# A change to a kernel

A Trainium2 kernel in raw Bass. Each change is traced through the code before it is run; then its result is given, and at the end why.

## The inputs

From the reference program:

~~~python
D_MODEL = 1024
BATCH = 1
SEQ = 1024
DEPTH = 1
DEC_BATCH = 8
DEC_SEQ = 1
PAST_LEN = 1024
PAGE_SIZE = 128
HEAD_DIM = 64
N_HEADS = 8
N_KV_HEADS = 2
GQA_GROUP = N_HEADS // N_KV_HEADS
WINDOW = 128
D_ATTN = N_HEADS * HEAD_DIM
D_KV = N_KV_HEADS * HEAD_DIM
D_LRU = 256
N_LRU_BLOCKS = 4
LRU_BLOCK = D_LRU // N_LRU_BLOCKS
LRU_CONV = 4
LRU_C = 8.0
D_SC = 256
SC_CONV = 3
D_MIX = D_ATTN + D_LRU + D_SC
D_IN = D_ATTN + 2 * D_KV + 2 * D_LRU + 3 * D_SC
D_FF = 2816
FFN_CONV = 3
EPS = 1e-6
kernel_name = "hymba_style_swa_rglru_shortconv_decoder_step"
_drawn_inputs = setup_inputs
def setup_inputs(seed: int = 0) -> dict:
    key = jax.random.key(seed)
    ks = jax.random.split(key, 32)
    nrm = jax.random.normal
    f32 = jnp.float32
    win = min(WINDOW, PAST_LEN)
    u = jax.random.uniform(ks[20], (DEPTH, D_LRU), f32, 0.9, 0.999)
    s = u ** (1.0 / LRU_C)
    lam = jnp.log(s) - jnp.log1p(-s)
    return {
        "x_prompt": nrm(ks[0], (BATCH, SEQ, D_MODEL), f32),
        "x_sample": nrm(ks[1], (DEC_BATCH, DEC_SEQ, D_MODEL), f32),
        "cache_k": nrm(ks[2], (DEPTH, DEC_BATCH, win, N_KV_HEADS, HEAD_DIM), f32),
        "cache_v": nrm(ks[3], (DEPTH, DEC_BATCH, win, N_KV_HEADS, HEAD_DIM), f32),
        "state_rglru": 0.5 * nrm(ks[4], (DEPTH, DEC_BATCH, D_LRU), f32),
        "state_lru_conv": 0.5 * nrm(ks[5], (DEPTH, DEC_BATCH, LRU_CONV - 1, D_LRU), f32),
        "state_sconv": 0.5 * nrm(ks[6], (DEPTH, DEC_BATCH, SC_CONV - 1, D_SC), f32),
        "state_ffn_conv": 0.5 * nrm(ks[7], (DEPTH, DEC_BATCH, FFN_CONV - 1, 2 * D_FF), f32),
        "g_mix": 1.0 + 0.02 * nrm(ks[8], (DEPTH, D_MODEL), f32),
        "w_in": nrm(ks[9], (DEPTH, D_MODEL, D_IN), f32) * D_MODEL ** -0.5,
        "sinks": 0.5 * nrm(ks[10], (DEPTH, N_HEADS), f32),
        "lru_conv_w": nrm(ks[11], (DEPTH, LRU_CONV, D_LRU), f32) * LRU_CONV ** -0.5,
        "lru_conv_b": 0.01 * nrm(ks[12], (DEPTH, D_LRU), f32),
        "lru_wa": nrm(ks[13], (DEPTH, N_LRU_BLOCKS, LRU_BLOCK, LRU_BLOCK), f32) * LRU_BLOCK ** -0.5,
        "lru_ba": 0.01 * nrm(ks[14], (DEPTH, D_LRU), f32),
        "lru_wi": nrm(ks[15], (DEPTH, N_LRU_BLOCKS, LRU_BLOCK, LRU_BLOCK), f32) * LRU_BLOCK ** -0.5,
        "lru_bi": 0.01 * nrm(ks[16], (DEPTH, D_LRU), f32),
        "lru_lambda": lam,
        "sc_conv_w": nrm(ks[17], (DEPTH, SC_CONV, D_SC), f32) * SC_CONV ** -0.5,
        "g_out": 1.0 + 0.02 * nrm(ks[18], (DEPTH, D_MIX), f32),
        "w_out": nrm(ks[19], (DEPTH, D_MIX, D_MODEL), f32) * D_MIX ** -0.5,
        "g_ffn": 1.0 + 0.02 * nrm(ks[21], (DEPTH, D_MODEL), f32),
        "w_up": nrm(ks[22], (DEPTH, D_MODEL, 2 * D_FF), f32) * D_MODEL ** -0.5,
        "ffn_conv_w": nrm(ks[23], (DEPTH, FFN_CONV, 2 * D_FF), f32) * FFN_CONV ** -0.5,
        "w_down": nrm(ks[24], (DEPTH, D_FF, D_MODEL), f32) * D_FF ** -0.5,
        "g_final": 1.0 + 0.02 * nrm(ks[25], (D_MODEL,), f32),
    }
def setup_inputs(seed=0):
    import zlib
    import numpy as np
    out = dict(_drawn_inputs(seed))
    spreads = {}
    factors = {'sinks': 8.0,
     'lru_ba': 8.0,
     'lru_bi': 8.0,
     'g_out': 29.919,
     'g_final': 21.907,
     'g_ffn': 7.19}
    for name, (base, spread) in spreads.items():
        noise = np.random.default_rng([zlib.crc32(name.encode()), seed]).standard_normal(out[name].shape)
        drawn = base * np.exp(spread * noise) if base else spread * noise
        out[name] = __import__('jax').numpy.asarray(drawn.astype(out[name].dtype))
    for name, factor in factors.items():
        out[name] = (out[name] * factor).astype(out[name].dtype)
    return out
~~~

## The kernel

This version passes the check below. Parts that the changes do not touch are left out, as marked.

~~~python
from contextlib import ExitStack
import numpy as np
import concourse.bass as bass
from concourse import mybir
F32 = mybir.dt.float32
F32R = mybir.dt.float32r
ALU = mybir.AluOpType
ACT = mybir.ActivationFunctionType
P = 128
D = 1024
KD = D // P
SEQ = 1024
NS = 8
T = SEQ + NS
NT = 3
TW = T // NT
LAST = TW - NS
HD = 64
G = 2
HG = 4
WIN = 128
NB = SEQ // WIN
# ... lines 23 to 29 left out
RAW, SPLIT = 3, 2
Z_SLOTS = 16
OUT_SLOT0 = Z_SLOTS
FFN_SLOT0 = OUT_SLOT0 + NT * KD
# ... lines 34 to 39 left out
FIRST_JOBS = tuple((s, t) for t in range(NT) for s in range(2))
FILL_JOB0 = NT * SC_SLOTS[0]
# ... lines 42 to 46 left out
UNITS = NB * G
FILLS = NT * 4 * KD // UNITS
# ... lines 49 to 51 left out
PER_SLOT = 6
# ... lines 53 to 56 left out
assert T % NT == 0 and TW % 2 == 0 and TW >= 256 and (PER_SLOT % RAW, PER_SLOT % SPLIT) == (0, 0)
def pe_tasks():
    after, order = {}, []
# ... lines 60 to 71 stand in the diff
        if i < 4:
            put(("step", i), ("sample", i), "V")
# ... lines 74 to 86 stand in the diff
        return FIRST_JOBS.index((s, NT - 1))
    if s < SB_SLOT0:
        return NT * (s + 1) - 1
    if s < Z_SLOTS:
        return OUT_JOB0 - 2 + s - SB_SLOT0
    if s < FFN_SLOT0:
        return OUT_JOB0 + s - OUT_SLOT0
    if s < FFN_SLOT0 + 2:
        return FFN_JOB0 + 4 + s - FFN_SLOT0
# ... lines 96 to 101 stand in the diff
    if j >= SB_JOB0:
        return SB_SLOT0 + (j - SB_JOB0) % 2, (j - SB_JOB0) // 2
    return divmod(j, NT)
def done_at(name):
    return TASK[name] + 1
def read_at(name):
    n = TASK[name]
    return sum(reader == ORDER[n][1] for _, reader in ORDER[: n + 1])
# ... lines 110 to 121 left out
def build(nc, dram, outs):
    ctx = ExitStack()
    with ctx:
        def sb(name, shape, dt=F32):
            return ctx.enter_context(nc.sbuf_tensor(name, shape, dt))
        def sem(name):
            return ctx.enter_context(nc.semaphore(name))
        x_sb = sb("x_sb", [P, KD, T])
        h_hi = sb("h_hi", [P, KD, T], F32R)
        h_lo = sb("h_lo", [P, KD, T], F32R)
        raw = [sb(f"raw{r}", [P, KD * P]) for r in range(RAW)]
        w_hi = [sb(f"w_hi{r}", [P, KD * P], F32R) for r in range(SPLIT)]
# ... lines 134 to 139 stand in the diff
        v_tok = zb[:, 5, 0:SEQ].rearrange("p (n d) -> p n d", n=NB)
        b_out = [zb[:, 6 + c, :] for c in range(2)]
        c_out = [zb[:, 8 + c, :] for c in range(2)]
        rstd = zb[:, 10, :]
# ... lines 144 to 150 left out
        sq_a = att[:, 0:HG * TW].rearrange("p (k t) -> p k t", k=HG)
        sq_c = att[:, HG * TW:6 * TW].rearrange("p (k t) -> p k t", k=2)
# ... lines 153 to 172 left out
        ones = sb("ones", [P, P])
        ident = sb("ident", [P, P])
        half = sb("half", [P, 2])
        eps = sb("eps", [P, 1])
# ... lines 177 to 194 left out
        XP = SEQ + 3 + 4 * NS
        XC = XP - 3
# ... lines 197 to 205 stand in the diff
        g_in = c_out
        y_c = [y_c0, vT]
# ... lines 208 to 224 left out
        psum = ctx.enter_context(nc.psum_tensor("psum", [P, 8 * 512], F32))
        job_ps = [psum[:, 512 * b:512 * b + TW] for b in range(3)]
        down_ps = [psum[:, 512 * (3 + b):512 * (3 + b) + TW] for b in range(4)]
        first_ps = job_ps + down_ps[0:3]
        gate_ps = down_ps[0:3]
# ... lines 230 to 235 stand in the diff
        x_back = [sem(f"x_back{m}") for m in range(KD)]
        const_landed = sem("const_landed")
# ... lines 238 to 244 left out
        w_hi_ready, w_lo_ready, w_lo2_ready = sem("w_hi_ready"), sem("w_lo_ready"), sem("w_lo2_ready")
        h_hi_ready, h_ready = sem("h_hi_ready"), sem("h_ready")
        job_done, job_read = sem("job_done"), sem("job_read")
        task_done, read_a, read_v = sem("task_done"), sem("read_a"), sem("read_v")
# ... lines 249 to 263 left out
        stage_ready, stored, kv_stored = sem("stage_ready"), sem("stored"), sem("kv_stored")
        def tile(t):
            return slice(t * TW, (t + 1) * TW)
        def f32(ap):
            return ap.bitcast(F32)
        block = ctx.enter_context(nc.Block())
        @block.sync
        def _(sp):
            w_dram = dram["w"]
            def load_slot(s, index, turn=None):
# ... lines 274 to 277 left out
                src = w_dram[index] if turn is None else w_dram[bass.ds(turn * PER_SLOT + index, 1)].rearrange("a p n -> (a p) n")
# ... lines 279 to 337 left out
            sp.wait_ge(kv_stored, 16 * 2)
            sp.wait_ge(stored, 16 * (7 + 4 * NT))
        @block.gpsimd
        def _(pool):
            link = Link(pool, p_link)
            nc.gpsimd.memset(ones[:, :], 1.0).then_inc(consts_made, 1)
            nc.gpsimd.memset(eps[:, :], EPS).then_inc(consts_made, 1)
# ... lines 345 to 348 left out
            link(nc.gpsimd.affine_select(out=half[:, 0:1], in_=half[:, 0:1], compare_op=ALU.is_gt, fill=0.0,
                                         base=HD, pattern=[[0, 1]], channel_multiplier=-1))
            nc.gpsimd.affine_select(out=half[:, 1:2], in_=half[:, 1:2], compare_op=ALU.is_ge, fill=0.0,
# ... lines 352 to 359 stand in the diff
            pool.wait_ge(sq_ready, NT)
            link(nc.gpsimd.memset(mask, 0.0))
            link(nc.gpsimd.affine_select(out=mask[:, 0:WIN], in_=mask[:, 0:WIN], compare_op=ALU.is_ge, fill=MASKED,
# ... lines 363 to 370 left out
            pool.wait_ge(w_lo_ready, N_SLOTS - 1)
            lo(N_SLOTS - 1)
        @block.scalar
        def _(act):
            link = Link(act, a_link)
# ... lines 376 to 383 stand in the diff
                    if c in DOWN_SLOTS:
# ... lines 385 to 396 stand in the diff
            nc.scalar.activation(small[:, 63:64], eps[:, 0:1], ACT.Copy)
            act.wait_ge(const_landed, 16)
            for t in range(NT):
                if t:
                    act.wait_ge(x_landed[t], 16)
                for k in range(KD):
                    if t == 0 and k % 2 == 0:
                        act.wait_ge(x0_landed[k // 2], 16)
                    nc.scalar.activation(h_hi[:, k, tile(t)], x_sb[:, k, tile(t)], ACT.Copy,
                                         scale=gain_mix[:, k:k + 1]).then_inc(h_hi_ready, 1)
# ... lines 407 to 414 left out
            root(("norm", "x", 0), rstd[:, tile(0)], D)
            hi(2)
            root(("norm", "x", 1), rstd[:, tile(1)], D)
            hi(3)
            root(("norm", "x", 2), rstd[:, tile(2)], D)
# ... lines 420 to 422 left out
            def sigmoids(c, w):
                for t in range(NT):
                    act.wait_ge(gates_done, 6 * c + 3 * w + t + 1)
                    nc.scalar.activation((r_a, i_g)[w][:, tile(t)], gate_ps[t], ACT.Sigmoid,
                                         bias=(lru_ba, lru_bi)[w][:, c:c + 1]).then_inc(gates_read, 1)
            def decays(c):
# ... lines 429 to 431 left out
                nc.scalar.activation(r_a, r_a, ACT.Exp, scale=neg_c8[:, c:c + 1]).then_inc(decay_ready, 1)
            def lru_sqrt(c):
                act.wait_ge(bx_ready, c + 1)
                nc.scalar.activation(conv_t[:, 0:T], conv_t[:, 0:T], ACT.Sqrt).then_inc(root_done, 1)
            def gelu(c):
                act.wait_ge(job_read, NT * (LG_SLOTS[c] + 1))
# ... lines 438 to 444 left out
            gelu(0)
# ... lines 446 to 455 stand in the diff
            hi(9)
            for t in range(NT):
                root(("norm", "B", t), rstd_b[:, tile(t)], 2 * P)
            hi(10)
            def exps(u):
                act.wait_ge(neg_max_ready, u + 1)
                b, low = u % 2, WIN if u < G else 0
                for c in range(HG):
                    nc.scalar.activation(probs[b][:, c, low:], probs[b][:, c, low:], ACT.Exp,
                                         bias=neg_max[b][:, c:c + 1], accum_out=sums[b][:, c:c + 1])
                nc.scalar.activation(sink_exp[b], sink_exp[b], ACT.Exp).then_inc(exp_done, 1)
            def probs_t_copy(u):
# ... lines 468 to 472 left out
                nc.scalar.activation(probs_t[:, 1, :], trans_ps[:, 1, :], ACT.Copy).then_inc(probs_t_ready, 1)
            for i in range(UNITS + 2):
# ... lines 475 to 484 left out
                if i % 4 == 0:
                    hi(11 + i // 4)
# ... lines 487 to 493 stand in the diff
                act.wait_ge(a_scaled, t + 1)
                act.wait_ge(job_done, SB_JOB0 + 2 * t + 2)
                for k in range(6):
                    ins = nc.scalar.activation(h_hi[:, k, tile(t)], zb[:, (k if k < 4 else k + 2), tile(t)], ACT.Copy)
                ins.then_inc(h_hi_ready, 1)
            def square_a(t):
                act.wait_ge(att_ready, UNITS)
                act.wait_ge(kv_stored, 16 * 2)
                if t > 1:
                    act.wait_ge(task_done, done_at(("norm", "A", t - 1)))
                square(q_sb[:, :, tile(t)], sq_a)
            def square_c(t):
                act.wait_ge(job_read, SB_JOB0 + 2 * t + 2)
# ... lines 507 to 509 left out
            def merged_c(t):
                act.wait_ge(cm_ready, t + 1)
                for k in range(2):
                    ins = nc.scalar.activation(h_hi[:, 6 + k, tile(t)], c_out[k][:, tile(t)], ACT.Copy)
                ins.then_inc(h_hi_ready, 1)
            def x2_hi(t, k0, k1):
                if k0 == 0:
                    act.wait_ge(job_done, OUT_JOB0 + KD * (t + 1))
                    if t:
                        act.wait_ge(task_done, done_at(("norm", "X", t - 1)))
                for k in range(k0, k1):
                    act.wait_ge(job_read, OUT_JOB0 + KD * t + k + 1)
                    nc.scalar.activation(h_hi[:, k, tile(t)], x_sb[:, k, tile(t)], ACT.Copy,
                                         scale=gain_ffn[:, k:k + 1]).then_inc(x2_hi_ready, 1)
                    if k > 2:
                        act.wait_ge(x2_added, (KD - 1) * t + k - 2)
# ... lines 526 to 554 stand in the diff
            def silu(n, i=None):
                act.wait_ge(conv_g_ready, n + 1 if i is None else i * 2 + (n + 1))
                nc.scalar.activation(y_g, y_g, ACT.Silu).then_inc(silu_done, 1)
            def split_act(n, downs, i=None):
                act.wait_ge(act_ready, n + 1 if i is None else i * 2 + (n + 1))
# ... lines 560 to 568 stand in the diff
            with act.Fori(0, LOOPS) as i:
                hi(LOOP_SLOT0 + 1, i)
                split_act(1, None, i)
                hi(LOOP_SLOT0 + 2, i)
# ... lines 573 to 587 left out
            def fin_root(t):
                act.wait_ge(fin_sum_done, KD * (t + 1))
                nc.scalar.activation(rstd[:, tile(t)], task_ps[:, 0:TW], ACT.Sqrt, bias=eps[:, 0:1],
                                     scale=1.0 / D).then_inc(fin_root_done, 1)
# ... lines 592 to 602 left out
        def _(dve):
            V = nc.vector
            link = Link(dve, v_link)
            def sq_tree(which, t, n, sq):
                dve.wait_ge(sq_ready, SQ_STEPS.index((which, t)) + 1)
                while n > 2:
                    n //= 2
                    link(V.tensor_tensor(sq[:, 0:n, :], sq[:, 0:n, :], sq[:, n:2 * n, :], ALU.add))
                V.tensor_tensor(sq[:, 0, :], sq[:, 0, :], sq[:, 1, :], ALU.add).then_inc(sq_sum_ready, 1)
            def reciprocal(name, dst):
                dve.wait_ge(read_a, read_at(name))
# ... lines 614 to 620 stand in the diff
            def x_split(t, ks):
                for k in ks:
                    dve.wait_ge(h_hi_ready, KD * t + k + 1)
                    V.scalar_tensor_tensor(out=h_lo[:, k, tile(t)], in0=x_sb[:, k, tile(t)],
                                           scalar=gain_mix[:, k:k + 1], in1=f32(h_hi[:, k, tile(t)]),
                                           op0=ALU.mult, op1=ALU.subtract).then_inc(h_ready, 1)
# ... lines 627 to 633 stand in the diff
                    V.tensor_tensor(dst[:, t * TW:SEQ], src[:, 0:LAST], scale[:, 0:LAST], ALU.mult)
                    V.tensor_tensor(sample_dst, src[:, LAST:], scale[:, LAST:], ALU.mult).then_inc(job_read, 1)
# ... lines 636 to 646 left out
            reciprocal(("norm", "x", 0), rstd[:, tile(0)])
# ... lines 648 to 654 left out
                reciprocal(("norm", "x", t), rstd[:, tile(t)])
# ... lines 656 to 675 left out
            def gate_input(c):
                dve.wait_ge(gates_read, 6 * c + 6)
                link(V.tensor_tensor(i_g, i_g, xc, ALU.mult))
            def lru_root(c):
                dve.wait_ge(decay_ready, c + 1)
                link(V.tensor_tensor(b_out[c], r_a, r_a, ALU.mult))
                V.scalar_tensor_tensor(out=conv_t[:, 0:T], in0=b_out[c], scalar=1.0, in1=conv_t[:, 0:T],
                                       op0=ALU.add, op1=ALU.mult).then_inc(bx_ready, 1)
            def lru_scan(c):
                dve.wait_ge(root_done, c + 1)
                link(V.tensor_tensor(i_g, i_g, conv_t[:, 0:T], ALU.mult))
                V.tensor_tensor_scan(b_out[c][:, 0:SEQ], r_a[:, 0:SEQ], i_g[:, 0:SEQ], 0.0, ALU.mult, ALU.add)
                link(V.tensor_tensor(b_out[c][:, SEQ:], r_a[:, SEQ:], h0[:, c, :], ALU.mult))
                link(V.tensor_tensor(b_out[c][:, SEQ:], b_out[c][:, SEQ:], i_g[:, SEQ:], ALU.add))
                link(V.tensor_copy(h_stage[:, c, :], b_out[c][:, SEQ - 1:]))
                dve.wait_ge(gelu_done, c + 1)
                V.tensor_tensor(b_out[c], b_out[c], g_in[c], ALU.mult).then_inc(b_ready, 1)
# ... lines 693 to 701 left out
            def sc_product(c, t):
                dve.wait_ge(job_read, NT * SU_SLOTS[c] + t + 1)
                n = TW if t < NT - 1 else LAST
                dst = pad3[:, 2 + t * TW:2 + t * TW + n]
# ... lines 706 to 710 left out
            def sc_conv(c):
                V.tensor_copy(sc_stage[:, c, 0:2], pad3[:, SEQ:SEQ + 2])
                stage = V.tensor_copy(sc_stage[:, c, 2:].rearrange("p (b k) -> p b k", b=NS), samples(pad3, 3)[:, :, 1:3])
                if c:
                    stage.then_inc(stage_ready, 1)
                    dve.wait_ge(kv_stored, 16 * 2)
                link(conv3(pad3, lambda k: sc_cw[:, c, k:k + 1], conv_t[:, 0:YC], y_c[c]))
# ... lines 718 to 723 stand in the diff
                dve.wait_ge(scores_done, u + 1)
# ... lines 725 to 735 left out
                V.tensor_tensor(sink_exp[b], sinks[:, g * HG:(g + 1) * HG], neg_max[b], ALU.add).then_inc(neg_max_ready, 1)
# ... lines 737 to 744 left out
            def att_evac(u):
                n, g = divmod(u, G)
                dve.wait_ge(task_done, done_at(("pv", u)))
                V.tensor_copy(q_sb[g * HD:(g + 1) * HD, :, n * WIN:(n + 1) * WIN],
                              task_ps[g * HD:(g + 1) * HD, :].rearrange("p (c q) -> p c q", c=HG)).then_inc(read_v, 1)
                dve.wait_ge(read_v, read_at(("pv", u)))
                dve.sem_inc(att_ready, 1)
            def bc(ap):
                return ap.unsqueeze(2).broadcast_to([ap.shape[0], NS, HG])
# ... lines 754 to 759 stand in the diff
                if k == 1:
                    link(V.tensor_scalar(s_sc[:, :, WIN], s_self, SCALE, None, ALU.mult))
                    V.tensor_scalar(s_sc[:, :, 0:WIN], task_ps[0:32, 0:2 * WIN].rearrange("p (g k) -> p g k", g=G),
                                    SCALE, None, ALU.mult).then_inc(read_v, 1)
                    dve.wait_ge(read_v, read_at(("sample", 1)))
# ... lines 765 to 785 left out
            for j in range(len(FIRST_JOBS), FILL_JOB0):
# ... lines 787 to 793 left out
                elif s in LG_SLOTS:
                    evac(j, g_in[LG_SLOTS.index(s)])
                elif s == V_SLOT:
                    evac(j, vT)
                else:
# ... lines 799 to 820 stand in the diff
            ins.then_inc(b_scaled, 1)
            def a_scale(t):
                reciprocal(("norm", "A", t), rstd_a[t])
                for k in range(HG):
                    ins = V.scalar_tensor_tensor(out=q_sb[:, k, tile(t)], in0=q_sb[:, k, tile(t)], scalar=gain_out[:, k:k + 1],
                                                 in1=rstd_a[t], op0=ALU.mult, op1=ALU.mult)
                ins.then_inc(a_scaled, 1)
# ... lines 828 to 839 left out
            def sb_evac(n):
                j = SB_JOB0 + n
                s, t = z_job(j)
                c = s - SB_SLOT0
                dve.wait_ge(job_done, j + 1)
                V.tensor_tensor(c_out[c][:, tile(t)], job_ps[j % 3], y_c[c][:, tile(t)], ALU.mult).then_inc(job_read, 1)
# ... lines 846 to 848 left out
            for i in range(UNITS + 2):
# ... lines 850 to 861 left out
                if i in FILL_END:
# ... lines 863 to 870 stand in the diff
                dve.wait_ge(h_hi_ready, X_SPLITS + 2 * t + 1)
                for k in range(k0, k1):
                    ins = V.tensor_tensor(h_lo[:, k, tile(t)], zb[:, (k if k < 4 else k + 2), tile(t)],
                                          f32(h_hi[:, k, tile(t)]), ALU.subtract)
                if k1 == 6:
                    ins.then_inc(h_ready, 1)
            def c_scale(t):
                reciprocal(("norm", "C", t), rstd_c[t])
                for c in range(2):
                    ins = V.scalar_tensor_tensor(out=c_out[c][:, tile(t)], in0=c_out[c][:, tile(t)],
                                                 scalar=gain_out[:, 6 + c:7 + c], in1=rstd_c[t],
                                                 op0=ALU.mult, op1=ALU.mult)
                ins.then_inc(cm_ready, 1)
# ... lines 884 to 890 left out
            def x2_lo(t, k0, k1):
                for k in range(k0, k1):
                    n = KD * t + k
                    dve.wait_ge(x2_hi_ready, n + 1)
                    V.scalar_tensor_tensor(out=h_lo[:, k, tile(t)], in0=x_sb[:, k, tile(t)],
                                           scalar=gain_ffn[:, k:k + 1], in1=f32(h_hi[:, k, tile(t)]),
                                           op0=ALU.mult, op1=ALU.subtract).then_inc(x2_ready, 1)
# ... lines 898 to 901 left out
                        V.tensor_tensor(x2_sum, x2_sum, x2_sq[k % 2], ALU.add).then_inc(x2_added, 1)
# ... lines 903 to 909 stand in the diff
                dve.wait_ge(job_done, OUT_JOB0 + j + 1)
# ... lines 911 to 949 stand in the diff
            def ffn_evac(job, t, pad, i, ps=None):
                dve.wait_ge(job_done, job + 1 if i is None else i * 12 + (job + 1))
                src, scale = job_ps[t] if ps is None else ps, rstd[:, tile(t)]
                if t < NT - 1:
                    V.tensor_tensor(pad[:, 2 + t * TW:2 + (t + 1) * TW], src, scale, ALU.mult).then_inc(job_read, 1)
                else:
                    V.tensor_tensor(pad[:, 2 + t * TW:2 + SEQ], src[:, 0:LAST], scale[:, 0:LAST], ALU.mult)
                    V.tensor_tensor(samples(pad, 3)[:, :, 2], src[:, LAST:], scale[:, LAST:], ALU.mult).then_inc(job_read, 1)
                    dve.wait_ge(job_read, job + 1 if i is None else i * 12 + (job + 1))
# ... lines 959 to 970 left out
            def up_half(n, i=None):
                link(ffn_conv(2 * n + 1, pad_u, yu_c, i))
                dve.wait_ge(silu_done, n + 1 if i is None else i * 2 + (n + 1))
                V.tensor_tensor(act_f, yg_c, yu_c, ALU.mult).then_inc(act_ready, 1)
            def act_rest(n, i=None):
                dve.wait_ge(act_hi_ready, n + 1 if i is None else i * 2 + (n + 1))
                V.tensor_tensor(act_lo[n % 2][:, :], act_f, f32(act_hi[n % 2][:, :]), ALU.subtract).then_inc(act_split, 1)
            def down_evac(d, i=None):
                half_, t, m = d // 12, d % 12 // 4, d % 4
                dve.wait_ge(down_done, d + 1 if i is None else i * 24 + (d + 1))
# ... lines 981 to 986 stand in the diff
            for f in range(len(FIRST_JOBS)):
                s, t = FIRST_JOBS[f]
# ... lines 989 to 999 stand in the diff
            ffn_evac(FFN_JOB0 + 7, 1, pad_g, None)
            ffn_evac(FFN_JOB0 + 8, 2, pad_g, None)
            gate_half(1)
            w_lo_ffn(LOOP_SLOT0)
# ... lines 1004 to 1091 left out
        def _(pe):
            mm = nc.tensor.matmul
            def passes(out, chunks):
                n = 3 * len(chunks)
                at = 0
                for wh, wl, xh, xl in chunks:
                    for a, b in ((wh, xh), (wh, xl), (wl, xh)):
                        ins = mm(out, a, b, start=(at == 0), stop=(at == n - 1))
                        at += 1
# ... lines 1101 to 1107 stand in the diff
                if i is None:
                    w_lo_wait(s, i)
                    pe.wait_ge(job_read, j - 5 if j in range(6, 9) or j in range(FFN_JOB0 + 6, FFN_JOB0 + 9) else j - 2)
                else:
                    w_lo_wait(s, i)
                    pe.wait_ge(job_read, i * 12 + (j - 2))
                return passes(job_ps[t], [(*wslot(s, k), h_hi[:, k, tile(t)], h_lo[:, k, tile(t)]) for k in range(KD)])
            def first_job(f, slot0, ready):
# ... lines 1116 to 1118 left out
                for k in range(KD):
                    if s == 0:
                        pe.wait_ge(ready, KD * t + k + 1)
                    wh, wl = wslot(slot0 + s, k)
# ... lines 1123 to 1126 left out
            def gates(c, w):
                pe.wait_ge(xc_ready, c + 1)
                if c == 0 and w == 0:
                    pe.wait_ge(gate_landed, 16 * 8)
                for t in range(NT):
                    n = 6 * c + 3 * w + t
                    if n >= NT:
                        pe.wait_ge(gates_read, n - NT + 1)
                    else:
                        pe.wait_ge(job_read, NT + t + 1)
                    col = (w * 2 + c) * P
                    mm(gate_ps[t], gate_w[:, col:col + P], xc[:, tile(t)], start=True, stop=True).then_inc(gates_done, 1)
            def fill(i, lo, hi):
                for chunk in range(FILLS * i + lo, FILLS * i + hi):
# ... lines 1141 to 1167 stand in the diff
                    if which == "X":
                        pe.wait_ge(x2_added, (KD - 1) * (t + 1))
                        total = x2_sum
                    else:
# ... lines 1172 to 1178 stand in the diff
                        ins = nc.tensor.transpose(task_ps[:, b * P:(b + 1) * P], vT[:, n * WIN:(n + 1) * WIN], ident[:, :])
                if kind == "pv":
# ... lines 1181 to 1185 left out
                    for s in blocks:
                        ins = mm(out, v_tok[:, n - 1 + s, g * HD:(g + 1) * HD], probs_t[:, s, :],
                                 start=(s == blocks[0]), stop=(s == 1))
                if kind == "sample":
                    sample(name[1]).then_inc(task_done, 1)
# ... lines 1191 to 1196 stand in the diff
                    for g in range(G):
                        rows = slice(g * HD, (g + 1) * HD)
# ... lines 1199 to 1241 left out
            for j in range(FILL_JOB0):
                if j < len(FIRST_JOBS):
# ... lines 1244 to 1260 stand in the diff
                    task(name)
                if i < UNITS:
                    fill(i, FILLS // 2, FILLS)
# ... lines 1264 to 1269 left out
            for j in range(NT * KD):
# ... lines 1271 to 1281 left out
                for k in range(KD):
                    if m == 0 and k == 6:
                        pe.wait_ge(h_ready, X_SPLITS + 2 * t + 2)
                    wh, wl = wslot(s, k)
# ... lines 1286 to 1351 left out
def kernel(**inputs):
# ... lines 1353 to 1356 left out
    cols = np.arange(2048)
# ... lines 1358 to 1411 left out
~~~

## The check

Each version is built for the chip and then run in the instruction-level simulator with its race detector on. The run must end, and the outputs must be finite and agree with the reference within bounds. A version can fail by a data race, a semaphore race, a deadlock, NaN or inf, wrong values, a read of memory that it has not written, or a refusal by the build. The simulator fills memory that was never written with NaN and refuses most reads of bytes that still belong to an earlier tile.

## Change 1, to the kernel above

~~~diff
--- before.py
+++ after.py
@@ -60,12 +60,12 @@
     def put(place, name, reader):
         after.setdefault(place, []).append(name)
         order.append((name, reader))
-    for t, j in enumerate((3, 5, 6)):
+    for t, j in enumerate((3, 5, 7)):
         put(j, ("norm", "x", t), "A")
     put(20, ("v", 0), "V")
     put(21, ("v", 1), "V")
     for t in range(NT):
-        put(25 + t, ("norm", "B", t), "A")
+        put(26 + t, ("norm", "B", t), "A")
     for i in range(UNITS + 2):
         if i >= 2:
             put(("step", i), ("pv", i - 2), "V")
@@ -74,13 +74,15 @@
         if i == 10:
             put(("step", i), ("norm", "A", 0), "A")
     put(SB_JOB0 + 2, ("norm", "C", 0), "A")
-    for o, name in ((1, "A1"), (3, "C1"), (8, "A2"), (10, "C2"), (18, "X0")):
+    for o, name in ((2, "A1"), (5, "C1"), (9, "A2"), (11, "C2"), (19, "X0")):
         put(OUT_JOB0 + o, ("norm", name[0], int(name[1])), "A")
     put(FFN_JOB0, ("norm", "X", 1), "A")
     put(FFN_JOB0 + 3, ("norm", "X", 2), "A")
     return after, order
 AFTER, ORDER = pe_tasks()
 TASK = {name: n for n, (name, _) in enumerate(ORDER)}
+SIDE = [name for name, _ in ORDER if name[0] == "sample" or name == ("norm", "A", 0)]
+MAIN = [name for name, _ in ORDER if name not in SIDE]
 SQ_STEPS = (("x", 0), ("x", 1), ("x", 2), ("B", 0), ("A", 0), ("C", 0), ("A", 1), ("C", 1), ("A", 2), ("C", 2))
 def last_job(s):
     if s < 2:
@@ -96,6 +98,14 @@
     if s < LOOP_SLOT0:
         return FFN_JOB0 + NT * (s - FFN_SLOT0 + 1) - 1
     return LOOP_JOB0 + 12 * LOOPS - 1
+def split_of(s):
+    if OUT_SLOT0 <= s < FFN_SLOT0:
+        return (2, 0, 1)[(s - OUT_SLOT0) % 3]
+    if FFN_SLOT0 <= s < FFN_SLOT0 + 2:
+        return 2 + s - FFN_SLOT0
+    return s % SPLIT
+def split_before(s):
+    return max((r for r in range(s) if split_of(r) == split_of(s)), default=None)
 def z_job(j):
     if j < len(FIRST_JOBS):
         return FIRST_JOBS[j]
@@ -134,6 +144,8 @@
         w_lo = [sb(f"w_lo{r}", [P, KD * P], F32R) for r in range(SPLIT)]
         act_hi = [sb(f"act_hi{r}", [P, T], F32R) for r in range(2)]
         act_lo = [sb(f"act_lo{r}", [P, T], F32R) for r in range(2)]
+        split_hi = w_hi + [a[:, 0:KD * P] for a in act_hi]
+        split_lo = w_lo + [a[:, 0:KD * P] for a in act_lo]
         zb = sb("zb", [P, 11, T])
         q_sb = zb[:, 0:HG, :]
         k_sb = zb[:, 4, :]
@@ -197,9 +209,8 @@
         x_pad, conv_t, xc, gates, vT, y_c0 = scratch(XP), scratch(XC), scratch(T), scratch(2 * T), scratch(T), scratch(T)
         r_a, i_g = gates[:, 0:T], gates[:, T:2 * T]
         sq_a0 = gates[:, 0:HG * TW].rearrange("p (k t) -> p k t", k=HG)
-        rstd_a0 = gates[:, HG * TW:(HG + 1) * TW]
         rstd_b = r_a
-        rstd_a = [rstd_a0] + [k_sb[:, t * TW:(t + 1) * TW] for t in range(1, NT)]
+        rstd_a = [k_sb[:, t * TW:(t + 1) * TW] for t in range(NT)]
         rstd_c = [zb[:, 5, t * TW:(t + 1) * TW] for t in range(NT)]
         gate_w = scratch(4 * P)
         mask = scratch(2 * WIN)
@@ -230,6 +241,7 @@
         score_ps = psum[:, 3 * 512:5 * 512].rearrange("p (c k) -> p c k", c=HG)
         trans_ps = psum[:, 5 * 512:7 * 512].rearrange("p (s q) -> p s q", s=2)
         task_ps = psum[:, 7 * 512:8 * 512]
+        side_ps = psum[:, 2 * 512:3 * 512]
         raw_landed = [sem(f"raw_landed{r}") for r in range(RAW)]
         x_landed = [sem(f"x_landed{t}") for t in range(NT)]
         x0_landed = [sem(f"x0_landed{p}") for p in range(4)]
@@ -352,8 +364,8 @@
                                     base=-HD, pattern=[[0, 1]], channel_multiplier=1).then_inc(consts_made, 1)
             def lo(s, width=KD * P):
                 pool.wait_ge(w_hi_ready, s + 1)
-                nc.gpsimd.tensor_tensor(w_lo[s % SPLIT][:, 0:width], raw[s % RAW][:, 0:width],
-                                        f32(w_hi[s % SPLIT][:, 0:width]), ALU.subtract).then_inc(w_lo_ready, 1)
+                nc.gpsimd.tensor_tensor(split_lo[split_of(s)][:, 0:width], raw[s % RAW][:, 0:width],
+                                        f32(split_hi[split_of(s)][:, 0:width]), ALU.subtract).then_inc(w_lo_ready, 1)
             pool.wait_ge(w_lo_ready, 2)
             lo(2)
             pool.wait_ge(h_ready, X_SPLITS)
@@ -376,8 +388,9 @@
             def hi(s, turn=None):
                 if turn is None:
                     act.wait_ge(raw_landed[s % RAW], 16 * (s // RAW + 1))
-                    if s >= SPLIT:
-                        act.wait_ge(job_done, last_job(s - SPLIT) + 1)
+                    before = split_before(s)
+                    if before is not None:
+                        act.wait_ge(job_done, last_job(before) + 1)
                 else:
                     act.wait_ge(raw_landed[s % RAW], turn * (16 * PER_SLOT // RAW) + 16 * (s // RAW + 1))
                     c = s - LOOP_SLOT0 - SPLIT
@@ -385,12 +398,12 @@
                         act.wait_ge(down_done, turn * 24 + 12 * (DOWN_SLOTS.index(c) + 1))
                     else:
                         act.wait_ge(job_done, turn * 12 + LOOP_JOB0 + JOBS_BY[c + 1])
-                nc.scalar.activation(w_hi[s % SPLIT][:, :], raw[s % RAW][:, :], ACT.Copy).then_inc(w_hi_ready, 1)
+                nc.scalar.activation(split_hi[split_of(s)][:, :], raw[s % RAW][:, :], ACT.Copy).then_inc(w_hi_ready, 1)
             def square(src, dst):
                 nc.scalar.activation(dst, src, ACT.Square).then_inc(sq_ready, 1)
             def root(name, dst, width):
                 act.wait_ge(task_done, done_at(name))
-                nc.scalar.activation(dst, task_ps[:, 0:TW], ACT.Sqrt, bias=eps[:, 0:1],
+                nc.scalar.activation(dst, (side_ps if name in SIDE else task_ps)[:, 0:TW], ACT.Sqrt, bias=eps[:, 0:1],
                                      scale=1.0 / width).then_inc(read_a, 1)
             act.dma_start(const[:, :], dram["const"]).then_inc(const_landed, 16)
             act.wait_ge(consts_made, 2)
@@ -446,10 +459,10 @@
             hi(6)
             hi(7)
             sigmoids(1, 0)
+            hi(8)
             sigmoids(1, 1)
             decays(1)
             lru_sqrt(1)
-            hi(8)
             gelu(1)
             act.wait_ge(b_ready, 2)
             square(zb[:, 6:8, :], sq_b)
@@ -487,7 +500,8 @@
                 if i == 8:
                     act.wait_ge(att_ready, 6)
                     square(q_sb[:, :, tile(0)], sq_a0)
-                if i == 11:
+                if i == UNITS:
+                    act.wait_ge(kv_stored, 16 * 2)
                     root(("norm", "A", 0), rstd_a[0], HG * P)
             def merged_ab(t):
                 act.wait_ge(b_scaled, 1)
@@ -526,29 +540,30 @@
                     nc.scalar.activation(x2_sq[k % 2] if k else x2_sum, x_sb[:, k, tile(t)],
                                          ACT.Square).then_inc(x2_sq_ready, 1)
             merged_ab(0)
+            hi(OUT_SLOT0)
             square_c(0)
             root(("norm", "C", 0), rstd_c[0], 2 * P)
+            hi(OUT_SLOT0 + 1)
             merged_c(0)
-            hi(OUT_SLOT0)
             for o in range(NT * KD):
-                hi(OUT_SLOT0 + o + 1)
+                if o + 2 < NT * KD + 3:
+                    hi(OUT_SLOT0 + o + 2)
                 if o in (0, 6):
                     square_a(1 + o // 6)
                 if o in (1, 7):
                     square_c(1 + o // 6)
-                if o in (1, 8):
-                    root(("norm", "A", 1 + o // 8), rstd_a[1 + o // 8], HG * P)
                 if o in (3, 10):
-                    root(("norm", "C", 1 + o // 10), rstd_c[1 + o // 10], 2 * P)
-                if o in (4, 11):
-                    merged_ab(1 + o // 11)
+                    root(("norm", "A", 1 + o // 10), rstd_a[1 + o // 10], HG * P)
+                if o in (5, 11):
+                    root(("norm", "C", 1 + o // 11), rstd_c[1 + o // 11], 2 * P)
                 if o in (5, 12):
-                    merged_c(1 + o // 12)
+                    merged_ab(1 + o // 12)
+                if o in (6, 13):
+                    merged_c(1 + o // 13)
                 if o in X2_AT:
                     x2_hi(*X2_AT[o])
-                if o == 18:
+                if o == 19:
                     root(("norm", "X", 0), rstd[:, tile(0)], D)
-            hi(FFN_SLOT0 + 1)
             root(("norm", "X", 1), rstd[:, tile(1)], D)
             x2_hi(2, 0, KD)
             root(("norm", "X", 2), rstd[:, tile(2)], D)
@@ -560,9 +575,9 @@
                 if downs is not None:
                     act.wait_ge(down_done, downs if i is None else i * 24 + downs)
                 nc.scalar.activation(act_hi[n % 2][:, :], act_f, ACT.Copy).then_inc(act_hi_ready, 1)
-            hi(FFN_SLOT0 + 2)
+            hi(FFN_SLOT0 + 3)
             silu(0)
-            hi(FFN_SLOT0 + 3)
+            act.wait_ge(job_done, last_job(FFN_SLOT0) + 1)
             split_act(0, None)
             hi(FFN_SLOT0 + 4)
             silu(1)
@@ -614,7 +629,7 @@
                 link(V.reciprocal(dst, dst))
             def w_lo_ffn(s, turn=None):
                 dve.wait_ge(w_hi_ready, s + 1 if turn is None else turn * PER_SLOT + (s + 1))
-                V.tensor_tensor(w_lo[s % SPLIT][:, :], raw[s % RAW][:, :], f32(w_hi[s % SPLIT][:, :]),
+                V.tensor_tensor(split_lo[split_of(s)][:, :], raw[s % RAW][:, :], f32(split_hi[split_of(s)][:, :]),
                                 ALU.subtract).then_inc(w_lo_ready, 1)
             def samples(pad, k):
                 return pad[:, SEQ + k - 1:SEQ + k - 1 + k * NS].rearrange("p (b k) -> p b k", b=NS)
@@ -627,7 +642,8 @@
             def evac(j, dst, sample_dst=None):
                 t = z_job(j)[1]
                 dve.wait_ge(job_done, j + 1)
-                src, scale = first_ps[j] if j < len(FIRST_JOBS) else job_ps[t], rstd[:, tile(t)]
+                src = first_ps[j] if j < len(FIRST_JOBS) else job_ps[t] if j < FILL_JOB0 else job_ps[(j - FILL_JOB0) % 2]
+                scale = rstd[:, tile(t)]
                 if sample_dst is None or t < NT - 1:
                     V.tensor_tensor(dst[:, tile(t)], src, scale, ALU.mult).then_inc(job_read, 1)
                 else:
@@ -718,6 +734,7 @@
                 ins = V.tensor_tensor(y_c[c], y_c[c], rstd, ALU.mult)
                 link(ins)
                 if c:
+                    dve.wait_ge(task_done, done_at(("norm", "A", 0)))
                     dve.sem_inc(scratch_free, 1)
             def score_max(u):
                 b, g, low = u % 2, u % G, WIN if u < G else 0
@@ -754,6 +771,7 @@
             def sample_task(k):
                 q_s = q_sb[:, :, SEQ:].rearrange("p c b -> p b c")
                 dve.wait_ge(task_done, done_at(("sample", k)))
+                task_ps = side_ps
                 if k == 0:
                     V.tensor_copy(s_self, task_ps[0:32, 64:66])
                     V.tensor_copy(s_t, task_ps[:, 0:64]).then_inc(read_v, 1)
@@ -799,22 +817,22 @@
                     evac(j, q_sb[:, s - Q_SLOT0, :])
                 if j in (7, 15):
                     conv_lru((j - 7) // 8)
-                if j in (12, 19):
-                    gate_input((j - 12) // 7)
-                if j in (13, 20):
-                    lru_root((j - 13) // 7)
-                if j in (14, 21):
-                    lru_scan((j - 14) // 7)
+                if j in (12, 21):
+                    gate_input((j - 12) // 9)
+                if j in (13, 22):
+                    lru_root((j - 13) // 9)
+                if j in (14, 23):
+                    lru_scan((j - 14) // 9)
                 if j in (20, 21):
                     n = j - 20
                     dve.wait_ge(task_done, done_at(("v", n)))
                     V.tensor_copy(v_tok[:, 4 * n:4 * n + 4, :],
                                   task_ps[:, :].rearrange("p (n d) -> p n d", n=4)).then_inc(read_v, 1)
-                if j == 23:
+                if j == 25:
                     dve.wait_ge(sq_ready, SQ_STEPS.index(("B", 0)) + 1)
                     V.tensor_tensor(sq_b[:, 0, :], sq_b[:, 0, :], sq_b[:, 1, :], ALU.add).then_inc(sq_sum_ready, 1)
-                if 26 <= j < 29:
-                    reciprocal(("norm", "B", j - 26), rstd_b[:, tile(j - 26)])
+                if 27 <= j < 30:
+                    reciprocal(("norm", "B", j - 27), rstd_b[:, tile(j - 27)])
             for c in range(2):
                 ins = V.scalar_tensor_tensor(out=b_out[c], in0=b_out[c], scalar=gain_out[:, 4 + c:5 + c], in1=rstd_b,
                                              op0=ALU.mult, op1=ALU.mult)
@@ -863,8 +881,6 @@
                     fill_evac(FILL_END[i])
                 if i == 9:
                     sq_tree("A", 0, HG, sq_a0)
-                if i == 12:
-                    a_scale(0)
                 if i >= UNITS:
                     sb_evac(i - UNITS)
             def ab_lo(t, k0, k1):
@@ -903,7 +919,7 @@
             def w_lo2(s):
                 dve.wait_ge(w_hi_ready, s + 1)
                 w = slice(KD * P // 2, KD * P)
-                V.tensor_tensor(w_lo[s % SPLIT][:, w], raw[s % RAW][:, w], f32(w_hi[s % SPLIT][:, w]),
+                V.tensor_tensor(split_lo[split_of(s)][:, w], raw[s % RAW][:, w], f32(split_hi[split_of(s)][:, w]),
                                 ALU.subtract).then_inc(w_lo2_ready, 1)
             def out_evac(j):
                 t, m = divmod(j, KD)
@@ -911,39 +927,40 @@
                 dve.wait_ge(x_back[m], 16)
                 V.tensor_tensor(x_sb[:, m, tile(t)], job_ps[(OUT_JOB0 + j) % 3], x_sb[:, m, tile(t)],
                                 ALU.add).then_inc(job_read, 1)
+            a_scale(0)
             sq_tree("C", 0, 2, sq_c)
+            sb_evac(2)
+            w_lo2(OUT_SLOT0)
             ab_lo(0, 0, 6)
-            sb_evac(2)
             sb_evac(3)
             c_scale(0)
+            w_lo2(OUT_SLOT0 + 1)
+            sb_evac(4)
             c_lo(0)
-            sb_evac(4)
-            w_lo2(OUT_SLOT0)
             sb_evac(5)
             for o in range(NT * KD):
-                if o + 1 < NT * KD:
-                    w_lo2(OUT_SLOT0 + o + 1)
+                if o + 2 < NT * KD:
+                    w_lo2(OUT_SLOT0 + o + 2)
                 else:
                     dve.wait_ge(w_lo_ready, FFN_SLOT0)
-                    w_lo_ffn(FFN_SLOT0)
+                    w_lo_ffn(OUT_SLOT0 + o + 2)
                 out_evac(o)
-                if o in (0, 7):
-                    sq_tree("A", 1 + o // 7, HG, sq_a)
-                if o in (2, 9):
-                    a_scale(1 + o // 9)
-                    sq_tree("C", 1 + o // 9, 2, sq_c)
-                if o in (4, 11):
-                    c_scale(1 + o // 11)
-                if o in (5, 6, 12, 13):
-                    t, k0 = 1 + o // 12, 3 * (o in (6, 13))
+                if o in (1, 8):
+                    sq_tree("A", 1 + o // 8, HG, sq_a)
+                if o in (3, 10):
+                    a_scale(1 + o // 10)
+                    sq_tree("C", 1 + o // 10, 2, sq_c)
+                if o in (5, 12):
+                    c_scale(1 + o // 12)
+                if o in (6, 7, 13, 14):
+                    t, k0 = 1 + o // 13, 3 * (o in (7, 14))
                     ab_lo(t, k0, k0 + 3)
                     if k0:
                         c_lo(t)
                 if o in X2_AT:
                     x2_lo(*X2_AT[o])
-                if o == 19:
+                if o == 20:
                     reciprocal(("norm", "X", 0), rstd[:, tile(0)])
-            w_lo_ffn(FFN_SLOT0 + 1)
             V.memset(pad_g[:, 0:2], 0.0)
             V.memset(pad_u[:, 0:2], 0.0)
             dve.wait_ge(state_landed, 16)
@@ -981,6 +998,7 @@
                 m += 4 * half_
                 V.tensor_tensor(x_sb[:, m, tile(t)], down_ps[d % 4], x_sb[:, m, tile(t)], ALU.add).then_inc(down_read, 1)
             x2_lo(2, 0, KD)
+            w_lo_ffn(FFN_SLOT0 + 2)
             reciprocal(("norm", "X", 1), rstd[:, tile(1)])
             carry_in(0, pad_g)
             carry_in(1, pad_u)
@@ -989,11 +1007,10 @@
                 if f == 4:
                     reciprocal(("norm", "X", 2), rstd[:, tile(2)])
                 ffn_evac(FFN_JOB0 + f, t, (pad_g, pad_u)[s], None, first_ps[f])
+            w_lo_ffn(FFN_SLOT0 + 3)
             gate_half(0)
-            w_lo_ffn(FFN_SLOT0 + 2)
             dve.wait_ge(conv_g_ready, 1)
             up_half(0)
-            w_lo_ffn(FFN_SLOT0 + 3)
             carry_in(2, pad_g)
             ffn_evac(FFN_JOB0 + 6, 0, pad_g, None)
             act_rest(0)
@@ -1101,7 +1118,7 @@
                 return ins
             def wslot(s, k):
                 cols = slice(k * P, (k + 1) * P)
-                return w_hi[s % SPLIT][:, cols], w_lo[s % SPLIT][:, cols]
+                return split_hi[split_of(s)][:, cols], split_lo[split_of(s)][:, cols]
             def w_lo_wait(s, i):
                 pe.wait_ge(w_lo_ready, s + 1 if i is None else i * PER_SLOT + (s + 1))
             def job(j, s, t, i=None):
@@ -1141,27 +1158,32 @@
                     n, k = divmod(chunk, KD)
                     j = FILL_JOB0 + n
                     s, t = z_job(j)
+                    out = job_ps[n % 2]
                     if k == 0:
                         w_lo_wait(s, None)
-                        pe.wait_ge(job_read, j - 2)
+                        pe.wait_ge(job_read, j - 2 if n < 2 else j - 1)
                     wh, wl = wslot(s, k)
-                    mm(job_ps[j % 3], wh, h_hi[:, k, tile(t)], start=(k == 0), stop=False)
-                    mm(job_ps[j % 3], wh, h_lo[:, k, tile(t)], start=False, stop=False)
-                    ins = mm(job_ps[j % 3], wl, h_hi[:, k, tile(t)], start=False, stop=(k == KD - 1))
+                    mm(out, wh, h_hi[:, k, tile(t)], start=(k == 0), stop=False)
+                    mm(out, wh, h_lo[:, k, tile(t)], start=False, stop=False)
+                    ins = mm(out, wl, h_hi[:, k, tile(t)], start=False, stop=(k == KD - 1))
                     if k == KD - 1:
                         ins.then_inc(job_done, 1)
             def sb_job(n):
                 j = SB_JOB0 + n
                 s, t = z_job(j)
                 w_lo_wait(s, None)
-                pe.wait_ge(job_read, j - 2)
+                pe.wait_ge(job_read, j - 1 if n < 2 else j - 2)
+                if n == 2:
+                    pe.wait_ge(read_a, read_at(("norm", "A", 0)))
                 passes(job_ps[j % 3], [(*wslot(s, k), h_hi[:, k, tile(t)], h_lo[:, k, tile(t)])
                                        for k in range(KD)]).then_inc(job_done, 1)
             def task(name):
-                n = TASK[name]
+                same = SIDE if name in SIDE else MAIN
+                n = same.index(name)
                 if n:
-                    before, reader = ORDER[n - 1]
-                    pe.wait_ge(read_a if reader == "A" else read_v, read_at(before))
+                    before = same[n - 1]
+                    pe.wait_ge(read_a if ORDER[TASK[before]][1] == "A" else read_v, read_at(before))
+                out_ps = side_ps if name in SIDE else task_ps
                 kind = name[0]
                 if kind == "norm":
                     _, which, t = name
@@ -1172,7 +1194,7 @@
                         pe.wait_ge(sq_sum_ready, SQ_STEPS.index((which, 0 if which == "B" else t)) + 1)
                         total = {"x": sq_x[t][:, 0, :], "B": sq_b[:, 0, tile(t)], "A": (sq_a if t else sq_a0)[:, 0, :],
                                  "C": sq_c[:, 0, :]}[which]
-                    ins = mm(task_ps[:, 0:TW], ones[:, :], total, start=True, stop=True)
+                    ins = mm(out_ps[:, 0:TW], ones[:, :], total, start=True, stop=True)
                 if kind == "v":
                     for b in range(4):
                         n = 4 * name[1] + b
@@ -1191,6 +1213,7 @@
                     return
                 ins.then_inc(task_done, 1)
             def sample(k):
+                task_ps = side_ps
                 if k == 0:
                     pe.wait_ge(s_ready, 1)
                     pe.wait_ge(cache_landed, 32)
@@ -1244,17 +1267,20 @@
                     first_job(j, 0, h_ready).then_inc(job_done, 1)
                 else:
                     job(j, *z_job(j)).then_inc(job_done, 1)
-                if j in (10, 11, 17, 18):
-                    gates(j // 16, (10, 11, 17, 18).index(j) % 2)
+                if j in (10, 11, 18, 19):
+                    gates(j // 16, (10, 11, 18, 19).index(j) % 2)
                 if j == 20:
                     pe.wait_ge(job_read, NT * (V_SLOT + 1))
                 for name in AFTER.get(j, []):
                     task(name)
-            pe.wait_ge(job_read, FILL_JOB0)
             for i in range(UNITS + 2):
                 if i < UNITS:
+                    if i == 0:
+                        fill(i, 0, FILLS // 2)
+                        pe.wait_ge(job_read, FILL_JOB0)
                     scores(i)
-                    fill(i, 0, FILLS // 2)
+                    if i:
+                        fill(i, 0, FILLS // 2)
                 else:
                     sb_job(i - UNITS)
                 for name in AFTER.get(("step", i), []):
~~~

### Trace

1. The diff, in order.
- `pe_tasks`: moves norm x2 to job 7, norm B to 26..28, and A1, C1, A2, C2, X0 to OUT jobs 2, 5, 9, 11, 19.
- `SIDE`/`MAIN`: the four samples and norm A0 go to `side_ps`, bank 2. The other tasks stay in bank 7.
- `split_of`/`split_before`: a new map from slot to split buffer. `split_hi`/`split_lo` add `act_hi`/`act_lo` columns 0..1023 as buffers 2 and 3.
- `rstd_a[0]` moves from `gates` to `k_sb`.
- `lo`, `hi`, `w_lo_ffn`, `w_lo2` and `wslot` use the new map. The `hi` calls move one slot earlier.
- Fill jobs use banks 0 and 1 by `n % 2`, with new `job_read` waits. `evac` follows.
- The `gate_input`/`lru_root`/`lru_scan`/`gates`/B steps shift. `scratch_free` gains a wait on norm A0.
- The OUT loops on ACT and DVE are rescheduled, and so is the start of the FFN.

2. Constants. `FILLS = 3*4*8/16 = 6` chunks per unit gives 96 chunks, or 12 fill jobs. `D_IN` is 2048, so there are 16 z slots. SC starts at slot 10, giving `FILL_JOB0` = 30, SB jobs 42..47, OUT jobs 48..71 and FFN from 72. `OUT_SLOT0` = 16 and `FFN_SLOT0` = 40.

3. Fill banks. Can job 30 overwrite an unread bank 0? Its last user is job 27, and `j - 2` = 28 reads covers it. Job 31 needs job 28 read, and waits for 29. Job 32 reuses bank 0 after job 30 and waits for 31 = `j - 1`. Job 41 waits for 40, which covers job 39. SB job 42 (bank 0, last used by 40) waits for 41. SB job 43 (bank 1, last used by 41) waits for 42. `evac` reads `(j - FILL_JOB0) % 2`, the same bank. Closed.

4. Bank 2. Job 29 is its last main user. `pe.wait_ge(job_read, FILL_JOB0)` at i = 0 comes before sample 0. The next user is SB job 44, which adds `read_a` for norm A0. Within SIDE each task waits for the preceding one's reader. `sample_task` and `sample` rebind `task_ps = side_ps` locally, before their printed use. PE still issues tasks in `ORDER`, so `done_at` stays correct. Closed.

5. `rstd_a[0]` = `k_sb` columns 0..343. Root A0 now runs at i = 16, after `kv_stored` 32. Prompt blocks 0..2 hold these columns and scores read them only through block 3, unit 7, which earlier softmax steps on ACT follow. `a_scale(0)` runs after the unit loop. Closed. The full body of `scores` is left out.

6. Gates. `gates(1,1)` after job 19 needs `gates_read` 7, supplied by `sigmoids(1,0)` ahead of `hi(8)`. `hi(8)` waits for `last_job(6) + 1` = 21, and PE reaches job 20 without the second sigmoids. DVE asks for 12 gate reads only at j = 21. No cycle.

7. The OUT rotation. Slots 16, 17, 18, 19 use buffers 2, 0, 1, 2. `hi(17)` waits for job 46, which needs only 44 reads, supplied by `sb_evac(1)`. In the loop, `hi(18+o)` waits for `job_done` 48+o. Job 47+o needs reads through 44+o, which are already done, so DVE at `w_lo2(18+o)` before `out_evac(o)` does not block. For o = 0 that is job 47, for o = 10 job 57, for o = 21 job 68. Root A1 at o = 3 follows norm A1 after OUT job 2. Root C1 at o = 5 follows OUT job 5, and `ab_lo` at 6 and 7 finishes before OUT job 8 is needed. Closed.

8. Buffers 2 and 3 in the FFN. Slot 40 is in `act_hi[0]`, last read by job 76. `split_act(0)` is preceded by `job_done >= 77`. Slot 41 is in `act_hi[1]`, last read by job 77, and `hi(44)` waits for 81 before `split_act(1)`. `act_lo` is written after `act_hi_ready`. Each AP is 1024 of 1032 columns. Closed.

9. Does every slot still receive its `hi`? The call `hi(11 + i // 4)` gives 11..15. Then come `hi(OUT_SLOT0)` = 16 and `hi(OUT_SLOT0 + 1)` = 17. In the loop, `if o + 2 < NT * KD + 3` tests o + 2 < 27, always true, and `hi(OUT_SLOT0 + o + 2)` runs 18 at o = 0, 29 at o = 11 and 41 at o = 23. The old `hi(FFN_SLOT0 + 1)` after the loop is gone, rightly. After root X2 the only definitions are `silu` and `split_act`, then `hi(FFN_SLOT0 + 3)` = 43, where `hi(FFN_SLOT0 + 2)` = 42 used to stand. `x2_hi` holds no `hi`. The hunk lengths (30 new lines from 540, then the definitions) leave no hidden line there. Slot 42 is never split.

10. Counts on `w_hi_ready`, one per `hi`. Slots 0..41 give 42. `hi(43)` gives 43. `hi(44)` would give 44.

11. DVE side. At o = 22 and 23 it runs `w_lo_ffn` for 40 and 41 (waits 41 and 42, met). After `x2_lo(2, 0, KD)` comes `w_lo_ffn(42)`, waiting for 43. ACT reaches `hi(43)` after root X2. That root needs norm X2 after PE job 75 and 21 `x2_added`, all before this point on DVE. So the wait is met, by the wrong slot's increment. The operation then subtracts `split_hi[0]`, still slot 38's, from `raw[0]`. Only `hi(42)` would have waited for `raw_landed[0]` at 240; `hi(43)` waits on `raw_landed[1]`. The Trainium skill's DMA page says completion is not FIFO per issuing engine. This may be reported as a data race; whether SP orders the landings is in lines left out.

12. Next on DVE come the six `ffn_evac`, then `w_lo_ffn(FFN_SLOT0 + 3)`, waiting for `w_hi_ready >= 44`. ACT after `hi(43)` runs `silu(0)`, waiting for `conv_g_ready >= 1`. That comes from `gate_half(0)`, which stands after `w_lo_ffn(43)` on DVE. The 44th increment is `hi(44)`, after `silu(0)` and `split_act(0)`. So DVE waits for ACT and ACT waits for DVE. No other printed line raises `w_hi_ready`. The cycle is closed on every schedule.

13. Weighing. The bank, side-task and buffer rotations close. Omitting `hi(42)` shifts the count by one. The certain outcome is the DVE/ACT cycle at `w_hi_ready` 44 against `conv_g_ready` 1. Just ahead of it lies the read of `raw[0]` without the wait for `raw_landed[0]`, which a race detector could name first if nothing else orders it. No wrong output can be delivered because the run does not end. A deadlock is forecast, with a data race as the alternative.

Verdict before the run: it deadlocks (chance of passing: 2 in 100).

### Result

The version deadlocked.

~~~text
DeadlockException: Deadlock detected!
simulate(): machine quiescent with 18 timeline(s) still parked — deadlock:
  core 0 I-1004: parked on SemWait { wait: SyncWait { sync_type: semaphore, id: 171, ant_name: Some("conv_g_ready"), wait_mode: sem_ge_imm, wait_value: Some(1), wait_reg: None }, receive_overhead_ns: 8 }
  core 0 I-2239: parked on SemWait { wait: SyncWait { sync_type: semaphore, id: 131, ant_name: Some("w_hi_ready"), wait_mode: sem_ge_imm, wait_value: Some(44), wait_reg: None }, receive_overhead_ns: 7 }
  core 0 I-272: parked on SemWait { wait: SyncWait { sync_type: semaphore, id: 131, ant_name: Some("w_hi_ready"), wait_mode: sem_ge_reg, wait_value: None, wait_reg: Some("SP_tmp_269") }, receive_overhead_ns: 0 }
[cut]
~~~

## Trying a fix

Steps 9 and 12 found this fault: I-1004 is the scalar queue in `silu(0)` at `conv_g_ready` 1, I-2239 the vector queue in `w_lo_ffn(FFN_SLOT0 + 3)` at `w_hi_ready` 44. I-272 is SP, its count in a register. The missing call is `hi(42)`.

~~~diff
--- before.py
+++ after.py
@@ -576,4 +576,5 @@
                     act.wait_ge(down_done, downs if i is None else i * 24 + downs)
                 nc.scalar.activation(act_hi[n % 2][:, :], act_f, ACT.Copy).then_inc(act_hi_ready, 1)
+            hi(FFN_SLOT0 + 2)
             hi(FFN_SLOT0 + 3)
             silu(0)
~~~

Slot 42 becomes increment 43 and slot 43 increment 44, both ahead of `silu(0)`, so `gate_half(0)` can run. `hi(42)` waits for 71 jobs, long done, and for its own load. The failed run shows that this point on ACT is reached while DVE stands at `w_lo_ffn(42)`. The risk is a hidden fault in the FFN, where the turn counts and SP's left-out waits have not yet been exercised. Chance of passing: 87 in 100.

The patched version passed the check.

The run confirms that slot 42's split before `hi(FFN_SLOT0 + 3)` lets the kernel end with right values, though the patched version was not run on a chip. The patch cures the fault and gives up no part of the change. It keeps one order: `w_lo_ffn(FFN_SLOT0 + 2)`, and `reciprocal(("norm", "X", 1), ...)` behind it, wait for ACT to pass the X2 root. The call could likely stand straight after the OUT loop, which was not tried.

## Why change 1 failed

The rule comes from the code: an in-order stream waits for ever if the increment that it needs lies behind a wait of its peer which only a later instruction of the stream itself can meet. Before the change, `hi(FFN_SLOT0 + 2)` gave slot 42 its own count, and `w_lo_ffn(FFN_SLOT0 + 3)` came after `gate_half(0)` and `up_half(0)`. A chip would hang too; the Trainium skill's page on debugging hangs names unsatisfiable semaphore waits as a cause.

The trace in hindsight. The forecast was right. Steps 9 and 10 found the missing slot and the count, and step 12 closed the cycle that the message shows.

Step 7 is false at one point: "`hi(18+o)` waits for `job_done` 48+o". At o = 23 the slot is 41, `split_of` gives 3, `split_before` gives None, and there is no `job_done` wait. The formula holds for o = 0..22.

Step 12 rests on the left-out body of `gate_half` for the source of `conv_g_ready`. The message fits that reading, and so does the pass.

The read of `raw[0]` without the wait for 240, which step 11 took for a possible data race, was not reported. The park at 44 fits DVE having passed the wait for 43. In the patched version `hi(42)` waits for that landing.

To carry over. When a change shifts per-slot calls earlier on one engine, list the slot numbers actually called and recount the shared semaphore against each peer's wait. Then check that the needed increment does not stand behind a wait which the waiting engine can satisfy only by instructions after its own wait.
